# A change to a kernel

A Trainium2 kernel in raw Bass. Each change is traced through the code before it is run; then its result is given, and at the end why.

## The inputs

From the reference program:

~~~python
D_MODEL = 1024
BATCH = 1
SEQ = 256
DEPTH = 4
DEC_BATCH = 8
DEC_SEQ = 1
PAST_LEN = 256
PAGE_SIZE = 128
N_MIXERS = 3
EPS = 1e-6
NEG = -1e30
TINY = 1e-30
D_FF = 2816
CONV_W = 3
HEAD_DIM = 64
NSA_HEADS = 16
NSA_GROUPS = 4
NSA_HPG = NSA_HEADS // NSA_GROUPS
CMP_BLOCK = 32
SEL_BLOCK = 64
CMP_PER_SEL = SEL_BLOCK // CMP_BLOCK
N_SEL = 8
WINDOW = 512
NSA_QB = 64
FORCE_SCORE = 1e4
NSA_QW = NSA_HEADS * HEAD_DIM
NSA_KVW = NSA_GROUPS * 6 * HEAD_DIM
NSA_IN = NSA_QW + NSA_KVW + NSA_HEADS * 3
DIFF_HEADS = 8
DIFF_KV_HEADS = 4
DIFF_REP = DIFF_HEADS // DIFF_KV_HEADS
DIFF_QW = DIFF_HEADS * 2 * HEAD_DIM
DIFF_IN = DIFF_QW + DIFF_KV_HEADS * 4 * HEAD_DIM
DIFF_QB = 128
N_CONV = (DEPTH + 2) // 3
N_NSA = (DEPTH + 1) // 3
N_DIFF = DEPTH // 3
kernel_name = 'hybrid_conv_nsa_diffattn_decoder_step'
_drawn_inputs = setup_inputs
def setup_inputs(seed: int = 0) -> dict:
    key = jax.random.key(seed)
    ks = jax.random.split(key, 24)
    f32 = jnp.float32
    def nrm(k, shape, scale):
        return jax.random.normal(k, shape, f32) * scale
    n_pages = PAST_LEN // PAGE_SIZE
    n_used = DEC_BATCH * n_pages
    n_phys = n_used + (n_used + 3) // 4
    w_buf = min(WINDOW, PAST_LEN)
    page_table = jax.random.permutation(ks[6], n_phys)[:n_used].reshape(DEC_BATCH, n_pages).astype(jnp.int32)
    return {
        'x_prompt': nrm(ks[0], (BATCH, SEQ, D_MODEL), 1.0),
        'x_sample': nrm(ks[1], (DEC_BATCH, DEC_SEQ, D_MODEL), 1.0),
        'state_conv': nrm(ks[2], (N_CONV, DEC_BATCH, CONV_W - 1, D_MODEL), 1.0),
        'cache_nsa': nrm(ks[3], (N_NSA, n_phys, PAGE_SIZE, NSA_GROUPS, 4 * HEAD_DIM), 1.0),
        'state_nsa_win': nrm(ks[4], (N_NSA, DEC_BATCH, w_buf, NSA_GROUPS, 2 * HEAD_DIM), 1.0),
        'cache_diff': nrm(ks[5], (N_DIFF, n_phys, PAGE_SIZE, DIFF_KV_HEADS, 4 * HEAD_DIM), 1.0),
        'page_table': page_table,
        'norm_g': 1.0 + nrm(ks[7], (DEPTH, 6, D_MODEL), 0.02),
        'ffn_w_in': nrm(ks[8], (DEPTH, 2, D_MODEL, 2 * D_FF), D_MODEL ** -0.5),
        'ffn_w_out': nrm(ks[9], (DEPTH, 2, D_FF, D_MODEL), D_FF ** -0.5),
        'conv_w_in': nrm(ks[10], (N_CONV, D_MODEL, 3 * D_MODEL), D_MODEL ** -0.5),
        'conv_w': nrm(ks[11], (N_CONV, CONV_W, D_MODEL), CONV_W ** -0.5),
        'conv_w_out': nrm(ks[12], (N_CONV, D_MODEL, D_MODEL), D_MODEL ** -0.5),
        'nsa_w_in': nrm(ks[13], (N_NSA, D_MODEL, NSA_IN), D_MODEL ** -0.5),
        'nsa_w_cmp': nrm(ks[14], (N_NSA, 2, CMP_BLOCK, HEAD_DIM), CMP_BLOCK ** -0.5),
        'nsa_w_out': nrm(ks[15], (N_NSA, NSA_QW, D_MODEL), NSA_QW ** -0.5),
        'diff_w_in': nrm(ks[16], (N_DIFF, D_MODEL, DIFF_IN), D_MODEL ** -0.5),
        'diff_lambda': nrm(ks[17], (N_DIFF, 4, HEAD_DIM), 0.1),
        'diff_subln_g': 1.0 + nrm(ks[18], (N_DIFF, 2 * HEAD_DIM), 0.02),
        'diff_w_out': nrm(ks[19], (N_DIFF, DIFF_QW, D_MODEL), DIFF_QW ** -0.5),
    }
def setup_inputs(seed=0):
    import zlib
    import numpy as np
    out = dict(_drawn_inputs(seed))
    spreads = {}
    factors = {}
    for name, (base, spread) in spreads.items():
        noise = np.random.default_rng([zlib.crc32(name.encode()), seed]).standard_normal(out[name].shape)
        drawn = base * np.exp(spread * noise) if base else spread * noise
        out[name] = __import__('jax').numpy.asarray(drawn.astype(out[name].dtype))
    for name, factor in factors.items():
        out[name] = (out[name] * factor).astype(out[name].dtype)
    return out
~~~

## The kernel

This version passes the check below. Parts that the changes do not touch are left out, as marked.

~~~python
import math
from contextlib import ExitStack
import concourse.bass as bass
from concourse import mybir
F32 = mybir.dt.float32
F32R = mybir.dt.float32r
BF16 = mybir.dt.bfloat16
I32 = mybir.dt.int32
ALU = mybir.AluOpType
ACT = mybir.ActivationFunctionType
AX_X = mybir.AxisListType.X
P = 128
D_MODEL = 1024
SEQ = 256
DEC = 8
T = SEQ + DEC
DEPTH = 4
# ... lines 18 to 20 left out
HEAD = 64
GROUPS = 4
CMP_BLOCK = 32
N_CMP = SEQ // CMP_BLOCK
# ... lines 25 to 27 left out
NC = D_MODEL // P
NF = D_FF // P
HC = 4
GT = 4
GC = GT * P
RING = 4
# ... lines 34 to 39 left out
TOK = [(0, P), (P, P), (SEQ, DEC)]
def lam_init(layer):
    return 0.8 - 0.6 * math.exp(-0.3 * layer)
class Group:
    def __init__(self, kind, n, unit0, units, sub, index, tiles=GT):
        self.kind, self.n, self.unit0, self.units, self.sub, self.index, self.tiles = \
# ... lines 46 to 51 left out
    subs, unit, index, attends, convs, hlow = [], 0, 0, 0, 0, 0
# ... lines 53 to 88 left out
def trunk_kernel(nc, x_prompt, x_sample, state_conv, cache_nsa, state_nsa_win, cache_diff, page_table,
# ... lines 90 to 93 left out
    subs, stage_order = make_plan()
    stage_of = {item: n for n, item in enumerate(stage_order)}
    n_norm = DEPTH * 6 * NC
    n_convw = 2 * 3 * NC
    gain_rows = n_norm + n_convw + 1
    cols_b = gain_rows - P
    ctx = ExitStack()
    with ctx:
        base = (nc.sbuf_base + 31) // 32 * 32
        cursor = [base]
        def place(name, shape, dt=F32, at=None):
            size = (math.prod(shape[1:]) * (2 if dt == BF16 else 4) + 31) // 32 * 32
            if at is None:
                at = cursor[0]
                cursor[0] += size
            return nc.alloc_sbuf_tensor_at(name, shape, dt, offset=at)
        def sem(name):
            return ctx.enter_context(nc.semaphore(name))
# ... lines 112 to 126 left out
        arena = cursor[0]
# ... lines 128 to 134 left out
        ident = place("ident", [P, P])
# ... lines 136 to 138 left out
        gains = place("gains", [P, gain_rows])
        conv_state = place("conv_state", [P, NC, 32])
        cmp_w = place("cmp_w", [P, CMP_BLOCK])
        cmp_w_tok = place("cmp_w_tok", [P, P])
        cmp_ok = place("cmp_ok", [P, 2, N_CMP])
        cmp_bias = place("cmp_bias", [P, 2, N_CMP])
# ... lines 145 to 153 left out
        minus_half = place("minus_half", [P, 32])
        pages = place("pages", [1, 16], I32)
        conv_tok = place("conv_tok", [18, D_MODEL], at=cursor[0])
        kv_sample = place("kv_sample", [DEC, NSA_KVW])
        small = place("small", [P, 288])
# ... lines 159 to 161 left out
        gates = small[:, 0:144].rearrange("p (t c) -> p t c", t=3)
        gate_rows = small[:, 144:147]
        lam = small[:, 147:148]
        neg_lam = small[:, 148:149]
# ... lines 166 to 171 stand in the diff
        sub_v, sub_r = small[:, 16:32], small[:, 0:16]
        mx, nmx, esum, coef = (small[:, 176 + 16 * k:192 + 16 * k].rearrange("p (b c) -> p b c", b=4)
                               for k in range(4))
        tok_in = place("tok_in", [P, 3, D_MODEL], at=arena)
        gain_a = place("gain_a", [P, P], at=arena + 12288)
        gain_b = place("gain_b", [cols_b, P], at=arena + 12800)
        state_tok = place("state_tok", [32, D_MODEL], at=arena + 13312)
        cmp_tok = place("cmp_tok", [CMP_BLOCK, P], at=arena + 17408)
        lam_in = place("lam_in", [P, 4, HEAD], at=arena + 17920)
# ... lines 181 to 185 left out
        q_t = place("q_t", [P, NC, T], at=y_at)
        o_tok = place("o_tok", [P, 2, D_MODEL], at=sq_at)
        z_prompt = place("z_prompt", [P, NC, SEQ], at=sq_at)
        k_odd = place("k_odd", [P, GROUPS, 2, SEQ], at=tmp_at)
        kv_t = place("kv_t", [P, NSA_KVT, T], at=arena)
        kv_tok = place("kv_tok", [P, 2, NSA_KVW], at=arena + 12672)
        probs = place("probs", [P, 2, 4, SEQ], at=arena + 24960)
# ... lines 193 to 199 stand in the diff
        cmp_s = place("cmp_s", [P, 2, 16, N_CMP], at=arena + 33152)
        cmp_e = place("cmp_e", [P, 2, 16, N_CMP], at=arena + 34176)
        cmp_m = place("cmp_m", [P, 2, 16], at=arena + 35200)
        cmp_pt = place("cmp_pt", [P, 2, P], at=arena + 36224)
# ... lines 204 to 221 left out
        ps = ctx.enter_context(nc.psum_tensor("ps", [P, 8, 512], F32))
# ... lines 223 to 227 left out
        x_updated = sem("x_updated")
# ... lines 229 to 246 left out
        post_added = sem("post_added")
        y_scaled = sem("y_scaled")
        conv_step = sem("conv_step")
# ... lines 250 to 255 stand in the diff
        pool_step = sem("pool_step")
        init_turned = sem("init_turned")
        init_copied = sem("init_copied")
        x_turned = sem("x_turned")
        lam_exp = sem("lam_exp")
# ... lines 261 to 320 left out
        dve_const = sem("dve_const")
        lam_summed = sem("lam_summed")
# ... lines 323 to 389 left out
        for s in subs:
# ... lines 391 to 394 left out
            if s.kind == "diff":
                a, b = value_home(s)
                homes["diff"] = [place("v_diff_a", [P, 4, 2, GROUPS, P], at=a),
                                 place("v_diff_b", [P, 4, 2, GROUPS, P], at=b)]
        @block.gpsimd
# ... lines 400 to 405 stand in the diff
            fill(tmp[:, 0, 0:256], 0.0)
            fill(tmp[:, 1, 0:256], 0.0)
            fill(tmp[:, 2, 0:32], 0.0)
            fill(mean_col[:, 0:1], 1.0 / D_MODEL)
# ... lines 410 to 415 left out
            pool.wait_ge(pool_step, n[0])
            def select(t, pattern, op, fill, base, mult):
                nc.gpsimd.affine_select(out=t, in_=t, compare_op=op, fill=fill, base=base,
                                        pattern=pattern, channel_multiplier=mult).then_inc(pool_step, 1)
                n[0] += 1
# ... lines 421 to 427 stand in the diff
            copy(causal[:, :], tmp[:, 0, 0:P])
            select(cmp_ok[:, :, :], [[P, 2], [-CMP_BLOCK, N_CMP]], ALU.is_ge, 0.0, -(CMP_BLOCK - 1), 1)
            nc.gpsimd.tensor_scalar(cmp_bias[:, :, :], cmp_ok[:, :, :], -1.0, -NEG, ALU.add, ALU.mult)\
# ... lines 431 to 444 left out
            for norm in range(2 * len(subs)):
                s = subs[norm // 2]
                if norm % 2 == 0:
                    for c in range(1, NC):
# ... lines 449 to 451 left out
                        nc.gpsimd.tensor_tensor(sum_pre[:, :], sum_pre[:, :] if c > 1 else sq[:, 0, :], sq[:, c, :],
                                                ALU.add).then_inc(pre_summed, 1)
                if s.kind == "nsa" and norm % 2:
                    for b in range(s.cache_units):
# ... lines 456 to 461 left out
                        if b < DEC:
                            page = wstage[:, t % RING, :, :].rearrange("p (t g) (h c) -> p t (g h) c", t=2, c=256)
                            keys = page[:, :, :, 128:192]
                        else:
                            keys = wstage[:, t % RING, 0:2, :].rearrange("p t (g c) -> p t g c", g=GROUPS)[:, :, :, 0:HEAD]
                        nc.gpsimd.tensor_copy(k_pairs[:, b % 2, :, :, :], keys).then_inc(keys_paired, 1)
# ... lines 468 to 474 left out
                if s.kind == "diff" and norm % 2:
                    pool.wait_ge(sub_var, 1)
                    nc.gpsimd.tensor_tensor(sub_r, sub_v, minus_half[:, 0:16], ALU.pow).then_inc(sub_rs, 1)
# ... lines 478 to 481 left out
                nc.gpsimd.tensor_tensor(rs[:, :], var[:, :], minus_half[:, 0:3], ALU.pow).then_inc(rs_ready, 1)
# ... lines 483 to 488 left out
        def _(act):
            split = [0]
            def split_to(upto):
                while split[0] < upto:
                    u = split[0]
                    t = stage_of["w", u]
                    act.wait_ge(loaded[t % RING], 32 * (t // RING + 1))
                    if u >= RING:
                        act.wait_ge(unit_used, u - RING + 1)
                    n, cols = unit_shape[u]
                    nc.scalar.activation(w_high_ring[:, u % RING, 0:n, 0:cols], wstage[:, t % RING, 0:n, 0:cols],
                                         ACT.Copy).then_inc(w_high, 1)
                    split[0] += 1
            def ffn_drain(gate, piece, chunk):
                act.wait_ge(gate_scaled, gate)
# ... lines 504 to 511 stand in the diff
            def attend(s):
# ... lines 513 to 518 stand in the diff
                    nc.scalar.activation(gates[0:DEC, 2, :], g_ps[0:DEC, 2, :], ACT.Tanh, scale=0.5)\
                        .then_inc(gates_tanh, 1)
                act.wait_ge(conv_stored, 16 * stores["conv_stored"])
                for n, (tt, j) in enumerate(BATCHES[kind]):
                    rows_n = TOK[tt][1]
                    dst = kv_tok[:, tt, 512 * j:512 * j + 512] if tt < 2 else kv_sample[:, 512 * j:512 * j + 512]
                    act.wait_ge(tok_turned, b0 + n + 1)
                    nc.scalar.activation(dst, ps[0:rows_n, n % 6, :], ACT.Copy).then_inc(tok_copied, 1)
# ... lines 527 to 539 left out
                if kind == "nsa":
# ... lines 541 to 545 left out
                    nc.scalar.activation(cmp_e[:, :, :, :], cmp_s[:, :, :, :], ACT.Exp, scale=SCALE).then_inc(cmp_exp, 1)
# ... lines 547 to 553 left out
                def keep_values(b):
# ... lines 555 to 558 left out
                    if kind == "diff":
                        dst, src = homes["diff"][b // 4][:, b % 4, :, :, :], page[:, :, :, 128:256]
                    elif b < DEC:
                        dst, src = homes["sel"][:, b, :, :, :], page[:, :, :, 192:256]
# ... lines 563 to 565 left out
                    nc.scalar.activation(dst, src, ACT.Copy).then_inc(cache_kept, 1)
# ... lines 567 to 571 left out
                for n in range(len(tasks) + 1):
                    if kind == "nsa" and n == DEC:
                        copy_scores(0)
                    if n < len(tasks):
                        m, keys = n0 + n, P * (tasks[n][0] + 1)
# ... lines 577 to 612 left out
                else:
                    act.wait_ge(z_turned, 1)
                    z = ps[:, 0:4, :].rearrange("p a (b t) -> p (a b) t", b=2)
# ... lines 616 to 627 stand in the diff
                    split_to(s.ins[0].end + 2)
                    ffn_drain(gates0 + 1, pieces0 + 1, slice(0, 2))
                    u0 = split[0]
# ... lines 631 to 685 left out
        def _(dve):
            V = nc.vector
            split = [0]
            def low_part(u, n, cols):
                V.tensor_tensor(w_low_ring[:, u % RING, 0:n, 0:cols],
                                wstage[:, stage_of["w", u] % RING, 0:n, 0:cols],
                                w_high_ring[:, u % RING, 0:n, 0:cols].bitcast(F32), ALU.subtract).then_inc(w_low, 1)
            def split_to(upto):
                while split[0] < upto:
                    u = split[0]
                    dve.wait_ge(w_high, u + 1)
                    low_part(u, *unit_shape[u])
                    split[0] += 1
            steps = {}
            def chain(ins, signal):
                steps[signal.name] = steps.get(signal.name, 0) + 1
                ins.then_inc(signal, 1)
                dve.wait_ge(signal, steps[signal.name])
# ... lines 704 to 719 left out
            def norm_var(norm):
                dve.wait_ge(stats_done, norm + 1)
                b = norm_bank(norm)
                V.tensor_scalar(var[:, 0:2], ps[:, b, 0:2], EPS, None, ALU.add).then_inc(var_ready, 1)
                V.tensor_scalar(var[0:DEC, 2:3], ps[0:DEC, b, 2:3], EPS, None, ALU.add).then_inc(var_ready, 1)
            def norm_copy(s):
                dve.wait_ge(bcast_done, 2 * s.i + 1)
                V.tensor_copy(r_pre[:, :], ps[:, norm_bank(2 * s.i), 8:8 + T]).then_inc(rstd_ready, 1)
                dve.wait_ge(rstd_ready, s.i + 1)
            def low_x(s, c):
                dve.wait_ge(x_updated, NC * s.i + c + 1)
                dve.wait_ge(x_high, NC * s.i + c + 1)
# ... lines 732 to 769 stand in the diff
            def conv_filter(s, c):
                for dst, taps in ((y[:, c, 0:SEQ], [u_prompt[:, c, j:j + SEQ] for j in range(3)]),
                                  (y[:, c, SEQ:T], [u_sample[:, c, j, :] for j in range(3)])):
                    chain(V.tensor_scalar(dst, taps[0], conv_tap(s, 0, c), None, ALU.mult), conv_step)
# ... lines 774 to 776 left out
            def drain(s, g):
                dve.wait_ge(unit_used, g.end)
                if g.kind in ("q", "kv"):
                    dst = (q_t if g.kind == "q" else kv_t)
# ... lines 781 to 785 left out
                elif g.kind == "conv_cv":
# ... lines 787 to 794 left out
                    dve.wait_ge(psum_drained, g.index + 1)
# ... lines 796 to 808 left out
                elif g.kind == "conv_b":
# ... lines 810 to 813 left out
                    dve.wait_ge(psum_drained, g.index + 1)
# ... lines 815 to 818 left out
            def attend(s):
                kind = s.kind
                n0, tasks = task0[kind], TASKS[kind]
                def step(ins):
                    chain(ins, att_step)
                def decode_queries():
                    src = q_t[:, :, SEQ:T]
                    dst = q_dec[:, :].rearrange("p (b c k) -> p c b k", b=DEC, k=2)
                    if kind == "diff":
                        step(V.memset(q_dec[:, :], 0.0))
                        step(V.tensor_copy(dst[0:64, :, :, 0], src[0:64]))
                        V.tensor_copy(dst[64:128, :, :, 1], src[64:128]).then_inc(dec_q, 1)
                    else:
                        step(V.memset(q_pair[:, :], 0.0))
                        step(V.tensor_copy(dst[0:64, :, :, 0], src[0:64]))
                        step(V.tensor_copy(dst[0:64, :, :, 1], src[64:128]))
                        by_pair = lambda t: t.rearrange("p (j e h) -> p j e h", e=2, h=4)
# ... lines 836 to 841 stand in the diff
                    step(V.tensor_tensor(cmp_prod[:, :, :, :],
                                         groups_t[:, :, 0, 0:SEQ].rearrange("p g (n l) -> p g n l", l=CMP_BLOCK),
# ... lines 844 to 850 stand in the diff
                    V.tensor_copy(k_odd[64:128, :, 1, :], groups_t[0:64, :, 2, 0:SEQ]).then_inc(keys_odd, 1)
                    dve.wait_ge(gates_tanh, 2)
                    for t, n in ((slice(0, 2), P), (slice(2, 3), DEC)):
                        V.tensor_scalar(gates[0:n, t, :], gates[0:n, t, :], 0.5, 0.5, ALU.mult, ALU.add)\
                            .then_inc(gates_ready, 1)
                    dve.wait_ge(cmp_turned, 1)
                    V.tensor_tensor(vc_diag[:, :, :], ps[:, 6, 0:HEAD].unsqueeze(1).broadcast_to([P, 16, HEAD]),
# ... lines 858 to 868 stand in the diff
                        .then_inc(cmp_shifted, 1)
                    dve.wait_ge(cmp_exp, 1)
                    step(V.tensor_tensor(cmp_e[:, :, :, :], cmp_e[:, :, :, :],
# ... lines 872 to 879 left out
                def task_max(n):
                    m, keys = n0 + n, P * (tasks[n][0] + 1)
# ... lines 882 to 887 left out
                def task_mix(n):
                    m, (qt, br, g) = n0 + n, tasks[n]
                    keys = P * (qt + 1)
# ... lines 891 to 901 left out
                    else:
                        step(V.tensor_scalar(cf[:, 2:4], cf[:, 2:4], lam, -1.0, ALU.mult, ALU.mult))
                        step(mix())
                        V.tensor_tensor(maps[:, 0:2, :], maps[:, 0:2, :], maps[:, 2:4, :], ALU.add).then_inc(at_mixed, 1)
                def task_add(n):
                    m, (qt, br, g) = n0 + n, tasks[n]
                    dve.wait_ge(at_pv, m + 1)
                    if kind == "diff":
                        V.tensor_copy(o_tok[:, qt, 256 * g:256 * g + 256], ps[:, 6, 0:256]).then_inc(at_scaled, 1)
# ... lines 911 to 1003 left out
                else:
# ... lines 1005 to 1019 left out
                    V.tensor_scalar(s_mx[0][0:64, :], ps[0:64, 6, 0:1], EPS, None, ALU.add).then_inc(sub_var, 1)
# ... lines 1021 to 1025 left out
            for s in subs:
# ... lines 1027 to 1031 left out
                if s.kind == "ffn":
                    gates0, pieces0, g1 = s.ffn * (NF // 2), s.h_before, s.ins[1]
                    ffn_drain(s.ins[0].set, s.ins[0].end, s.ins[0].index, gates0, pieces0, slice(0, 2))
                    u0 = split[0]
                    with dve.Fori(0, (NF // 2 - 1) // 2) as i:
                        for k in range(2):
# ... lines 1038 to 1041 left out
                            ffn_drain(s.ins[1 + k].set, i * 4 + s.ins[1 + k].end, i * 2 + (g1.index + k), i * 2 + (gates0 + 1 + k),
# ... lines 1043 to 1053 left out
                V.tensor_reduce(sum_post[:, :], sq[:, 0:GT, :].rearrange("p c t -> p t c"),
                                AX_X, ALU.add).then_inc(psum_drained, 1)
                dve.wait_ge(psum_drained, s.outs[0].index + 1)
# ... lines 1057 to 1071 left out
                for c in range(NC):
                    dve.wait_ge(y_scaled, NC * s.i + c + 1)
                    V.tensor_tensor(x[:, c, :], x[:, c, :], y[:, c, :], ALU.add).then_inc(x_updated, 1)
# ... lines 1075 to 1078 left out
                if s.i + 1 < len(subs):
                    dve.wait_ge(x_updated, NC * (s.i + 2))
                    low_x(subs[s.i + 1], NC - 1)
        @block.tensor
        def _(pe):
            MM = nc.tensor.matmul
            TR = nc.tensor.transpose
# ... lines 1086 to 1098 left out
            def norm_bcast(norm):
                pe.wait_ge(rs_ready, 3 * (norm + 1))
                b = norm_bank(norm)
                for tt, (t0, n) in enumerate(TOK):
                    out = ps[:, b, 8 + t0:8 + t0 + n]
                    MM(out, rs_hi[0:n, tt:tt + 1].broadcast_to([n, P]), ident_r[0:n, 0:n], start=(tt == 0), stop=False,
                       skip_group_check=True)
                    mm = MM(out, rs_lo[0:n, tt:tt + 1].broadcast_to([n, P]), ident_r[0:n, 0:n], start=False, stop=True,
                            skip_group_check=True)
# ... lines 1108 to 1113 stand in the diff
                    pe.wait_ge(w_low, u + 1)
                    if second and k == 0:
                        for tile in range(GT):
# ... lines 1117 to 1122 left out
                    else:
                        for j in range(HC):
# ... lines 1125 to 1135 left out
                                            stop=(c == NC - 1))
                                continue
                            for tile in range(g.tiles):
# ... lines 1139 to 1159 stand in the diff
                pe.wait_ge(psum_drained, s.ins[-1].index + 1)
                if kind == "nsa":
                    for tt, (t0, n) in enumerate(TOK):
                        mm = TR(ps[0:n, 7, P * tt:P * tt + P], gate_t1[:, t0:t0 + n], ident[:, :])
                    mm.then_inc(gates_turned, 1)
                for n, (tt, j) in enumerate(BATCHES[kind]):
                    t0, rows_n = TOK[tt]
# ... lines 1167 to 1171 left out
                pe.wait_ge(tok_copied, b0 + len(BATCHES[kind]))
                if kind == "nsa":
                    pe.wait_ge(cmp_keys, 1)
# ... lines 1175 to 1187 stand in the diff
                    for qt in range(2):
                        mm = TR(ps[:, 7, P * qt:P * qt + P], cmp_e[:, qt, :, :].rearrange("p h n -> p (h n)"), ident[:, :])
                    mm.then_inc(cmp_pt_done, 1)
                    pe.wait_ge(cmp_pt_copied, 1)
                    pe.wait_ge(cmp_vals, 1)
                    for c in range(NC):
                        mm = MM(ps[:, c // 2, 256 * (c % 2):256 * (c % 2) + 256],
                                vc_diag[:, 2 * c:2 * c + 2, :].rearrange("p h d -> p (h d)"),
                                cmp_pt[:, :, :].rearrange("p t q -> p (t q)"), start=True, stop=True,
                                skip_group_check=True)
# ... lines 1198 to 1200 left out
                def task_scores(n):
# ... lines 1202 to 1204 left out
                    keys = P * (qt + 1)
                    for i in range(4):
                        odd, a = i // 2, i % 2
# ... lines 1208 to 1211 left out
                        bank, col = 2 * (m % 2) + odd, 256 * a
                        MM(ps[:, bank, col:col + keys], q_t[64 * odd:64 * odd + 64, 2 * g + a, P * qt:P * qt + P], k,
                           start=(a == 0), stop=False, skip_group_check=True)
                    for i in range(4):
                        bank, col = 2 * (m % 2) + i // 2, 256 * (i % 2) + P * qt
                        mm = MM(ps[:, bank, col:col + P], ident_b[:, :], causal[:, :], start=False, stop=True,
                                skip_group_check=True)
                    mm.then_inc(at_scores, 1)
                def task_turn(n):
# ... lines 1221 to 1224 left out
                    for i in range(4 if kind == "nsa" else 2):
                        for kt in range(qt + 1):
                            col = 256 * (i % 2) + P * kt
# ... lines 1228 to 1251 left out
                    tiles = [(q, 0), (q, 1)] if kind == "nsa" else [(q // 2, 2 * (q % 2)), (q // 2, 2 * (q % 2) + 1)]
# ... lines 1253 to 1361 left out
                if kind == "nsa":
                    pe.wait_ge(kc_copied, 1)
                    MM(ps[:, 4, 0:256], q_dec[0:64, :], kc_dec[0:64, :], start=True, stop=False, skip_group_check=True)
                    MM(ps[:, 4, 0:256], ident_b[:, :], own_cmp[:, :, :].rearrange("p j n -> p (j n)"),
                       start=False, stop=True, skip_group_check=True).then_inc(dec_scores, 1)
# ... lines 1367 to 1379 left out
                else:
# ... lines 1381 to 1387 left out
                    MM(ps[0:64, 6, 0:1], o_dec[:, 0:64], mean_col[:, 1:2], start=True, stop=True).then_inc(sub_stats, 1)
# ... lines 1389 to 1391 left out
            for s in subs:
# ... lines 1393 to 1395 left out
                pe.wait_ge(psum_drained, g0.index)
                norm_stats(2 * s.i, sum_pre)
                group_units(s, g1)
                if s.kind == "ffn":
                    with pe.Fori(0, (NF // 2 - 3) // 2) as i:
                        for k in range(2):
                            g = s.ins[2 + k]
                            pe.wait_ge(psum_drained, i * 2 + (g.index - 1))
# ... lines 1404 to 1418 left out
                for g in s.outs:
                    pe.wait_ge(psum_drained, g.index - 1)
# ... lines 1421 to 1442 left out
                pe.wait_ge(psum_drained, s.outs[1].index + 1)
# ... lines 1444 to 1446 left out
                if s.kind == "conv":
                    pe.wait_ge(conv_gathered, s.conv + 1)
                    b = 4 * s.outs[0].set
                    pe.wait_ge(psum_drained, s.outs[0].index + 1)
# ... lines 1451 to 1454 left out
            pe.wait_ge(x_updated, NC * (len(subs) + 1))
            for c in range(6):
                tt, half = c // 2, c % 2
                t0, n = TOK[tt]
                for j in range(4):
                    mm = TR(ps[0:n, c, P * j:P * j + P], x[:, 4 * half + j, t0:t0 + n], ident[:, :])
# ... lines 1461 to 1483 stand in the diff
                kind, n = stage_order[t - RING]
                if kind == "w":
                    sp.wait_ge(w_low, n + 1)
                else:
                    if n < 2 * DEC:
                        sp.wait_ge(keys_paired, n + 1)
                    else:
                        sp.wait_ge(cache_turned, pieces_to(n))
                    sp.wait_ge(cache_kept, n + 1)
                    if n < DEC:
                        sp.wait_ge(cache_prod, n + 1)
            def load(t, *parts):
                for dst, src in parts:
                    sp.dma_start(dst, src).then_inc(loaded[t % RING], 16)
            def chunks(t, w, k0, n, c0, cols=GC):
# ... lines 1499 to 1505 left out
            for s in subs:
# ... lines 1507 to 1524 left out
                if s.kind == "ffn":
                    load_in(s.ins[0])
                    load_in(s.ins[1])
                    g2 = s.ins[2]
                    cols = w_in.rearrange("(c p) (m n) -> m p c n", p=P, n=256)
                    with sp.Fori(0, (NF // 2 - 3) // 2) as i:
                        for k in range(4):
                            t0 = stage_of["w", g2.unit0 + k]
                            sp.wait_ge(w_low, i * 4 + (g2.unit0 + k - RING + 1))
                            for half, off in ((0, 0), (1, NF // 2)):
                                m = i * 2 + (2 + k // 2 + off)
                                sp.dma_start(wstage[:, t0 % RING, :, 256 * half:256 * half + 256],
                                             cols[bass.ds(m, 1), :, HC * (k % 2):HC * (k % 2) + HC, :]
                                             .rearrange("m p c n -> (m p) c n")).then_inc(loaded[t0 % RING], 16)
# ... lines 1539 to 1548 left out
                for g, k in outs[:2]:
                    load_out(g, k)
                if s.cache_units:
# ... lines 1552 to 1558 stand in the diff
                        for pg in range(N_PAGES):
                            page = sp.value_load(pages[0:1, 2 * b + pg:2 * b + pg + 1], min_val=0,
                                                 max_val=cache.shape[0] - 1)
# ... lines 1562 to 1564 left out
                    for b in range(DEC if s.kind == "nsa" else 0):
# ... lines 1566 to 1568 left out
                        for kt in range(2):
                            sp.dma_start(wstage[:, t % RING, kt, :], win[:, kt, :]).then_inc(loaded[t % RING], 16)
# ... lines 1571 to 1576 left out
            for signal in (gates_out, tok_stored, conv_stored, win_moved, y_stored):
                sp.wait_ge(signal, 16 * stores[signal.name])
# ... lines 1579 to 1599 left out
~~~

## The check

Each version is built for the chip and then run in the instruction-level simulator with its race detector on. The run must end, and the outputs must be finite and agree with the reference within bounds. A version can fail by a data race, a semaphore race, a deadlock, NaN or inf, wrong values, a read of memory that it has not written, or a refusal by the build. The simulator fills memory that was never written with NaN and refuses most reads of bytes that still belong to an earlier tile.

## Change 1, to the kernel above

~~~diff
--- before.py
+++ after.py
@@ -166,6 +166,7 @@
         even_row = small[:, 149:150]
         dec_sign = small[:, 150:151]
         s_mx, s_nmx, s_sum, s_coef = ([small[:, 161 + 3 * k + r:162 + 3 * k + r] for r in range(3)] for k in range(4))
+        warm = small[:, 151:152]
         lam_s = small[:, 156:158]
         lam_e = small[:, 158:160]
         sub_gain = small[:, 160:161]
@@ -193,7 +194,7 @@
         probs_t = place("probs_t", [P, 2, 4, 2, P], at=arena + 33152)
         vc_diag = place("vc_diag", [P, 16, HEAD], at=arena + 41344)
         kc_t = place("kc_t", [P, GROUPS, N_CMP], at=arena + 45440)
-        kc_odd = place("kc_odd", [P, GROUPS, N_CMP], at=arena + 45568)
+        kc_diag = place("kc_diag", [P, GROUPS, 2, N_CMP], at=arena + 45440 + 640)
         vc_rep = place("vc_rep", [P, GROUPS, 4, N_CMP], at=arena + 45696)
         gate_t1 = place("gate_t1", [P, T], at=sq_at)
         cmp_prod = place("cmp_prod", [P, GROUPS, N_CMP, CMP_BLOCK], at=arena + 24960)
@@ -250,6 +251,10 @@
         conv_gathered = sem("conv_gathered")
         conv_turned = sem("conv_turned")
         conv_copied = sem("conv_copied")
+        ident_ready = sem("ident_ready")
+        gains_loaded = sem("gains_loaded")
+        gains_turned = sem("gains_turned")
+        gains_copied = sem("gains_copied")
         small_loaded = sem("small_loaded")
         xs_loaded = sem("xs_loaded")
         consts_ready = sem("consts_ready")
@@ -400,6 +405,9 @@
         def _(pool):
             fill = lambda t, v: nc.gpsimd.memset(t, v).then_inc(pool_step, 1)
             fill(ident[:, :], 0.0)
+            pool.wait_ge(pool_step, 1)
+            nc.gpsimd.affine_select(out=ident[:, :], in_=ident[:, :], compare_op=ALU.not_equal, fill=1.0, base=0,
+                                    pattern=[[-1, P]], channel_multiplier=1).then_inc(ident_ready, 1)
             fill(cmp_ok[:, :, :], 1.0)
             fill(head_of_row[:, :], 1.0)
             fill(block_of_row[:, :], 1.0)
@@ -421,7 +429,7 @@
                 pool.wait_ge(pool_step, n[0])
             def copy(dst, src):
                 nc.gpsimd.tensor_copy(dst, src).then_inc(consts_ready, 1)
-            select(ident[:, :], [[-1, P]], ALU.not_equal, 1.0, 0, 1)
+            pool.wait_ge(ident_ready, 1)
             copy(ident_b[:, :], ident[:, :])
             copy(ident_r[:, :], ident[:, :])
             select(tmp[:, 0, 0:P], [[-1, P]], ALU.is_ge, NEG, 0, 1)
@@ -504,8 +512,8 @@
                 nc.scalar.activation(tanh_t, gate_t, ACT.Tanh, scale=0.5).then_inc(tanh_done, 1)
                 act.wait_ge(h_full, piece)
                 nc.scalar.activation(h_hi[:, chunk, :], prod_t, ACT.Copy).then_inc(h_high, 1)
-            def new_x(s):
-                for c in range(NC):
+            def new_x(s, chunks=range(NC)):
+                for c in chunks:
                     act.wait_ge(x_updated, NC * s.i + c + 1)
                     nc.scalar.activation(x_hi[:, c, :], x[:, c, :], ACT.Copy, scale=pre_gain(s, c)).then_inc(x_high, 1)
                     nc.scalar.activation(sq[:, c, :], x[:, c, :], ACT.Square).then_inc(x_squared, 1)
@@ -513,6 +521,8 @@
                 kind = s.kind
                 tiles, b0, n0 = KV_TILES[kind], batch0[kind], task0[kind]
                 if kind == "nsa":
+                    act.wait_ge(lam_summed, 2)
+                    nc.scalar.activation(lam_e, lam_s, ACT.Exp).then_inc(lam_exp, 1)
                     act.wait_ge(gates_turned, 1)
                     g_ps = ps[:, 7, 0:3 * P].rearrange("p (t c) -> p t c", t=3)[:, :, P - 48:P]
                     nc.scalar.activation(gates[:, 0:2, :], g_ps[:, 0:2, :], ACT.Tanh, scale=0.5).then_inc(gates_tanh, 1)
@@ -616,12 +626,23 @@
                 nc.scalar.activation(h_hi[:, 0:NC, 0:SEQ], z, ACT.Copy, scale=scale).then_inc(z_high, 1)
                 act.wait_ge(dec_placed, s.attend + 1)
                 nc.scalar.activation(h_hi[:, 0:NC, SEQ:T], z_dec[:, :, :], ACT.Copy, scale=scale).then_inc(z_high, 1)
-            act.wait_ge(small_loaded, 192)
+            act.wait_ge(pool_step, 12)
+            nc.scalar.activation(warm, minus_half[:, 0:1], ACT.Exp)
+            act.wait_ge(xs_loaded, 32)
+            small_in = lambda dst, src: act.dma_start(dst, src).then_inc(small_loaded, 16)
+            small_in(lam_in[:, :, :].rearrange("p a d -> p (a d)"),
+                     diff_lambda.rearrange("a b d -> a (b d)").broadcast_to([P, 4 * HEAD]))
+            small_in(state_tok[:, :], state_conv.rearrange("v b s n -> (v b s) n"))
+            small_in(cmp_tok[:, :].rearrange("l (k d) -> l k d", k=2), nsa_w_cmp[0].rearrange("k l d -> l k d"))
+            for n in range(4):
+                small_in(cmp_w_tok[32 * n:32 * n + 32, :].rearrange("l (k d) -> l k d", k=2),
+                         nsa_w_cmp[0].rearrange("k l d -> l k d"))
+            small_in(pages[:, :], page_table.rearrange("(a b) n -> a (b n)", a=1))
+            split_to(1)
+            act.wait_ge(gains_copied, 1)
+            new_x(subs[0], range(0, 4))
             split_to(2)
-            act.wait_ge(lam_summed, 2)
-            nc.scalar.activation(lam_e, lam_s, ACT.Exp).then_inc(lam_exp, 1)
-            act.wait_ge(init_copied, 5)
-            new_x(subs[0])
+            new_x(subs[0], range(4, NC))
             for s in subs:
                 if s.kind == "ffn":
                     gates0, pieces0 = s.ffn * (NF // 2), s.h_before
@@ -732,38 +753,38 @@
                 V.scalar_tensor_tensor(out=x_lo[:, c, :], in0=x[:, c, :], scalar=pre_gain(s, c),
                                        in1=x_hi[:, c, :].bitcast(F32), op0=ALU.mult, op1=ALU.subtract)\
                     .then_inc(x_low, 1)
-            dve.wait_ge(small_loaded, 192)
+            def copy_x(c):
+                dve.wait_ge(x_turned, c + 1)
+                V.tensor_copy(x[:, c, :], ps[:, c % 7, 0:T]).then_inc(x_updated, 1)
+            for c in range(NC - 1):
+                copy_x(c)
+            dve.wait_ge(gains_turned, 1)
+            V.tensor_copy(gains[:, :], ps[:, 7, 0:gain_rows]).then_inc(gains_copied, 1)
+            copy_x(NC - 1)
+            dve.wait_ge(gains_copied, 1)
+            halves = gains[:, 0:n_norm].rearrange("p (l j c) -> p l j c", l=DEPTH, j=6)
+            V.tensor_scalar(halves[:, :, 1, :], halves[:, :, 1, :], 0.5, None, ALU.mult).then_inc(gains_copied, 1)
+            V.tensor_scalar(halves[:, :, 5, :], halves[:, :, 5, :], 0.5, None, ALU.mult).then_inc(gains_copied, 1)
+            dve.wait_ge(gains_copied, 3)
+            split_to(1)
+            for c in range(4):
+                low_x(subs[0], c)
+            split_to(2)
+            for c in range(4, NC):
+                low_x(subs[0], c)
+            dve.wait_ge(init_turned, 1)
+            V.tensor_copy(cmp_w[:, :], ps[:, 4, 256:288]).then_inc(init_copied, 1)
+            V.tensor_copy(conv_state[:, :, :], ps[:, 5, 0:256].rearrange("p (c r) -> p c r", c=NC))\
+                .then_inc(init_copied, 1)
+            dve.wait_ge(small_loaded, 128)
             dve.wait_ge(consts_ready, 6)
             V.tensor_tensor(lam_p[:, :, :], lam_in[:, 0:4:2, :], lam_in[:, 1:4:2, :], ALU.mult).then_inc(lam_summed, 1)
             dve.wait_ge(lam_summed, 1)
             V.tensor_reduce(lam_s, lam_p[:, :, :], AX_X, ALU.add).then_inc(lam_summed, 1)
             V.tensor_reduce(even_row, even_tmp[:, :], AX_X, ALU.max).then_inc(dve_const, 1)
             steps["dve_const"] = 1
-            dve.wait_ge(init_turned, 1)
-            V.tensor_copy(gains[:, :], ps[:, 0, 0:gain_rows]).then_inc(init_copied, 1)
-            V.tensor_copy(cmp_w[:, :], ps[:, 0, 256:288]).then_inc(init_copied, 1)
-            V.tensor_copy(conv_state[:, :, :], ps[:, 1, 0:256].rearrange("p (c r) -> p c r", c=NC))\
-                .then_inc(init_copied, 1)
-            dve.wait_ge(init_copied, 3)
-            halves = gains[:, 0:n_norm].rearrange("p (l j c) -> p l j c", l=DEPTH, j=6)
-            V.tensor_scalar(halves[:, :, 1, :], halves[:, :, 1, :], 0.5, None, ALU.mult).then_inc(init_copied, 1)
-            V.tensor_scalar(halves[:, :, 5, :], halves[:, :, 5, :], 0.5, None, ALU.mult).then_inc(init_copied, 1)
-            dve.wait_ge(init_copied, 5)
-            dve.wait_ge(lam_exp, 1)
-            chain(V.tensor_tensor(lam, lam_e[:, 0:1], lam_e[:, 1:2], ALU.subtract), dve_const)
-            chain(V.tensor_scalar(lam, lam, lam_init(2), None, ALU.add), dve_const)
-            chain(V.tensor_scalar(dec_sign, lam, 1.0, None, ALU.add), dve_const)
-            chain(V.tensor_tensor(dec_sign, dec_sign, even_row, ALU.mult), dve_const)
-            chain(V.tensor_tensor(dec_sign, dec_sign, lam, ALU.subtract), dve_const)
-            chain(V.tensor_scalar(sub_gain, gains[:, gain_rows - 1:gain_rows], 1.0 - lam_init(2), None, ALU.mult),
-                  dve_const)
-            for c in range(NC):
-                dve.wait_ge(x_turned, c + 1)
-                V.tensor_copy(x[:, c, :], ps[:, c, 0:T]).then_inc(x_updated, 1)
-            split_to(2)
-            for c in range(NC):
-                dve.wait_ge(x_updated, NC)
-                low_x(subs[0], c)
+            dve.wait_ge(lam_summed, 2)
+            dve.wait_ge(dve_const, 1)
             def conv_tap(s, j, c):
                 k = n_norm + (3 * s.conv + j) * NC + c
                 return gains[:, k:k + 1]
@@ -836,6 +857,15 @@
                         step(V.tensor_copy(by_pair(q_pair[0:64, :])[:, :, 0, :], by_pair(q_dec[0:64, :])[:, :, 0, :]))
                         V.tensor_copy(by_pair(q_pair[64:128, :])[:, :, 1, :], by_pair(q_dec[0:64, :])[:, :, 1, :])\
                             .then_inc(dec_q, 1)
+                if kind == "nsa":
+                    dve.wait_ge(lam_exp, 1)
+                    chain(V.tensor_tensor(lam, lam_e[:, 0:1], lam_e[:, 1:2], ALU.subtract), dve_const)
+                    chain(V.tensor_scalar(lam, lam, lam_init(2), None, ALU.add), dve_const)
+                    chain(V.tensor_scalar(dec_sign, lam, 1.0, None, ALU.add), dve_const)
+                    chain(V.tensor_tensor(dec_sign, dec_sign, even_row, ALU.mult), dve_const)
+                    chain(V.tensor_tensor(dec_sign, dec_sign, lam, ALU.subtract), dve_const)
+                    chain(V.tensor_scalar(sub_gain, gains[:, gain_rows - 1:gain_rows], 1.0 - lam_init(2), None, ALU.mult),
+                          dve_const)
                 dve.wait_ge(psum_drained, s.ins[-1].index + 1)
                 if kind == "nsa":
                     groups_t = kv_t[:, :, :].rearrange("p (g k) t -> p g k t", k=3)
@@ -844,7 +874,9 @@
                                          cmp_w[:, :].unsqueeze(1).unsqueeze(1).broadcast_to(
                                              [P, GROUPS, N_CMP, CMP_BLOCK]), ALU.mult))
                     step(V.tensor_reduce(kc_t[:, :, :], cmp_prod[:, :, :, :], AX_X, ALU.add))
-                    step(V.tensor_copy(kc_odd[64:128, :, :], kc_t[0:64, :, :]))
+                    step(V.memset(kc_diag[:, :, :, :], 0.0))
+                    step(V.tensor_copy(kc_diag[0:64, :, 0, :], kc_t[0:64, :, :]))
+                    step(V.tensor_copy(kc_diag[64:128, :, 1, :], kc_t[0:64, :, :]))
                     V.tensor_copy(vc_rep[64:128, :, :, :], kc_t[64:128, :, :].unsqueeze(2).broadcast_to(
                         [64, GROUPS, 4, N_CMP])).then_inc(cmp_keys, 1)
                     V.tensor_copy(k_odd[64:128, :, 0, :], groups_t[0:64, :, 1, 0:SEQ]).then_inc(keys_odd, 1)
@@ -858,11 +890,9 @@
                                     head_of_row[:, :].unsqueeze(2).broadcast_to([P, 16, HEAD]), ALU.mult)\
                         .then_inc(cmp_vals, 1)
                     dve.wait_ge(cmp_scores, 1)
-                    for qt in range(2):
-                        step(V.tensor_tensor(
-                            cmp_s[:, qt, :, :].rearrange("p (a k) n -> p a k n", k=2),
-                            ps[:, 4:6, 64 * qt:64 * qt + 64].rearrange("p k (a n) -> p a k n", n=N_CMP),
-                            cmp_bias[:, qt, :].unsqueeze(1).unsqueeze(1).broadcast_to([P, 8, 2, N_CMP]), ALU.add))
+                    step(V.tensor_tensor(cmp_s[:, :, :, :],
+                                         ps[:, 4, 0:256].rearrange("p (q h n) -> p q h n", q=2, n=N_CMP),
+                                         cmp_bias[:, :, :].unsqueeze(2).broadcast_to([P, 2, 16, N_CMP]), ALU.add))
                     step(V.tensor_reduce(cmp_m[:, :, :], cmp_s[:, :, :, :], AX_X, ALU.max))
                     m_all = cmp_m[:, :, :].unsqueeze(3).broadcast_to([P, 2, 16, N_CMP])
                     V.tensor_tensor(cmp_s[:, :, :, :], cmp_s[:, :, :, :], m_all, ALU.subtract)\
@@ -1108,6 +1138,9 @@
                 mm.then_inc(bcast_done, 1)
             def group_units(s, g):
                 first_of_sub, second = g is s.ins[0], g is s.ins[1]
+                if g.index == 1:
+                    pe.wait_ge(init_copied, 2)
+                    pe.wait_ge(gains_copied, 1)
                 if g.index >= 2:
                     pe.wait_ge(psum_drained, g.index - 1)
                 for k, u in enumerate(range(g.unit0, g.end)):
@@ -1139,21 +1172,27 @@
                                 mm = products(4 * g.set + tile, u, j, tile, x_hi[:, c, :], x_lo[:, c, :],
                                               c == 0, c == NC - 1)
                     mm.then_inc(unit_used, 1)
-            pe.wait_ge(small_loaded, 192)
+            def turn_x(c):
+                for tt, (t0, n) in enumerate(TOK):
+                    mm = TR(ps[:, c % 7, t0:t0 + n], tok_in[0:n, tt, c * P:c * P + P], ident[0:n, 0:n])
+                mm.then_inc(x_turned, 1)
+            pe.wait_ge(ident_ready, 1)
+            pe.wait_ge(xs_loaded, 32)
+            for c in range(NC - 1):
+                turn_x(c)
+            pe.wait_ge(gains_loaded, 64)
+            TR(ps[:, 7, 0:P], gain_a[:, :], ident[:, :])
+            TR(ps[:, 7, P:P + cols_b], gain_b[:, :], ident[0:cols_b, 0:cols_b]).then_inc(gains_turned, 1)
+            pe.wait_ge(x_updated, 1)
+            turn_x(NC - 1)
+            pe.wait_ge(x_updated, NC - 1)
+            pe.wait_ge(small_loaded, 128)
+            TR(ps[:, 4, 256:288], cmp_tok[:, :], ident[0:32, 0:32])
+            for c in range(NC):
+                mm = TR(ps[:, 5, 32 * c:32 * c + 32], state_tok[:, c * P:c * P + P], ident[0:32, 0:32])
+            mm.then_inc(init_turned, 1)
+            pe.wait_ge(x_updated, NC)
             pe.wait_ge(consts_ready, 6)
-            TR(ps[:, 0, 0:P], gain_a[:, :], ident[:, :])
-            TR(ps[:, 0, P:P + cols_b], gain_b[:, :], ident[0:cols_b, 0:cols_b])
-            TR(ps[:, 0, 256:288], cmp_tok[:, :], ident[0:32, 0:32])
-            for c in range(NC):
-                mm = TR(ps[:, 1, 32 * c:32 * c + 32], state_tok[:, c * P:c * P + P], ident[0:32, 0:32])
-            mm.then_inc(init_turned, 1)
-            pe.wait_ge(xs_loaded, 32)
-            pe.wait_ge(init_copied, 3)
-            for c in range(NC):
-                for tt, (t0, n) in enumerate(TOK):
-                    mm = TR(ps[:, c, t0:t0 + n], tok_in[0:n, tt, c * P:c * P + P], ident[0:n, 0:n])
-                mm.then_inc(x_turned, 1)
-            pe.wait_ge(x_updated, NC)
             def attend(s):
                 kind = s.kind
                 n0, b0, tasks = task0[kind], batch0[kind], TASKS[kind]
@@ -1175,13 +1214,11 @@
                     TR(ps[:, 6, 0:HEAD], vc_rep[64:128, :, :, :].rearrange("p g h n -> p (g h n)"),
                        ident[64:128, 64:128]).then_inc(cmp_turned, 1)
                     for qt in range(2):
-                        for h in range(16):
-                            g, odd = h // 4, h % 2
-                            keys = kc_odd[64:128, g, :] if odd else kc_t[0:64, g, :]
-                            col = 64 * qt + N_CMP * (h // 2)
-                            mm = MM(ps[:, 4 + odd, col:col + N_CMP],
-                                    q_t[64 * odd:64 * odd + 64, h // 2, P * qt:P * qt + P], keys,
-                                    start=(qt == 0 and h < 2), stop=True, skip_group_check=True)
+                        for c in range(NC):
+                            col = P * qt + 2 * N_CMP * c
+                            mm = MM(ps[:, 4, col:col + 2 * N_CMP], q_t[:, c, P * qt:P * qt + P],
+                                    kc_diag[:, c // 2, :, :].rearrange("p k n -> p (k n)"), start=True, stop=True,
+                                    skip_group_check=True)
                     mm.then_inc(cmp_scores, 1)
                     pe.wait_ge(cmp_probs, 1)
                     pe.wait_ge(gates_tanh, 2)
@@ -1461,23 +1498,14 @@
                 mm.then_inc(y_turned, 1)
         @block.sync
         def _(sp):
-            sp.dma_start(pages[:, :], page_table.rearrange("(a b) n -> a (b n)", a=1)).then_inc(small_loaded, 16)
-            g2 = norm_g.rearrange("l j (c p) -> (l j c) p", p=P)
-            sp.dma_start(gain_a[:, :], g2[0:P, :]).then_inc(small_loaded, 16)
-            sp.dma_start(gain_b[0:n_norm - P, :], g2[P:n_norm, :]).then_inc(small_loaded, 16)
-            sp.dma_start(gain_b[n_norm - P:cols_b - 1, :], conv_w.rearrange("v j (c p) -> (v j c) p", p=P))\
-                .then_inc(small_loaded, 16)
-            sp.dma_start(gain_b[cols_b - 1:cols_b, :], diff_subln_g).then_inc(small_loaded, 16)
-            sp.dma_start(state_tok[:, :], state_conv.rearrange("v b s n -> (v b s) n")).then_inc(small_loaded, 16)
-            sp.dma_start(cmp_tok[:, :].rearrange("l (k d) -> l k d", k=2), nsa_w_cmp[0].rearrange("k l d -> l k d"))\
-                .then_inc(small_loaded, 16)
-            for n in range(4):
-                sp.dma_start(cmp_w_tok[32 * n:32 * n + 32, :].rearrange("l (k d) -> l k d", k=2),
-                             nsa_w_cmp[0].rearrange("k l d -> l k d")).then_inc(small_loaded, 16)
-            sp.dma_start(lam_in[:, :, :].rearrange("p a d -> p (a d)"),
-                         diff_lambda.rearrange("a b d -> a (b d)").broadcast_to([P, 4 * HEAD])).then_inc(small_loaded, 16)
             sp.dma_start(tok_in[:, 0:2, :], x_prompt[0].rearrange("(t p) n -> p t n", p=P)).then_inc(xs_loaded, 16)
             sp.dma_start(tok_in[0:DEC, 2, :], x_sample.rearrange("b t n -> (b t) n")).then_inc(xs_loaded, 16)
+            g2 = norm_g.rearrange("l j (c p) -> (l j c) p", p=P)
+            sp.dma_start(gain_a[:, :], g2[0:P, :]).then_inc(gains_loaded, 16)
+            sp.dma_start(gain_b[0:n_norm - P, :], g2[P:n_norm, :]).then_inc(gains_loaded, 16)
+            sp.dma_start(gain_b[n_norm - P:cols_b - 1, :], conv_w.rearrange("v j (c p) -> (v j c) p", p=P))\
+                .then_inc(gains_loaded, 16)
+            sp.dma_start(gain_b[cols_b - 1:cols_b, :], diff_subln_g).then_inc(gains_loaded, 16)
             def slot_free(t):
                 if t < RING:
                     return
@@ -1552,7 +1580,7 @@
                     cache = cache_nsa[0] if s.kind == "nsa" else cache_diff[0]
                     cv = cache.rearrange("g p h n -> g p (h n)")
                     if s.kind == "nsa":
-                        sp.wait_ge(small_loaded, 192)
+                        sp.wait_ge(small_loaded, 128)
                     for b in range(DEC):
                         t = stage_of["c", s.cache0 + b]
                         slot_free(t)
~~~

### Trace

1. The hunks, in order.
   - `warm` is a new column 151 of `small`.
   - `kc_odd` goes; `kc_diag` [P,4,2,8] is placed at `arena + 45440 + 640`, with `vc_rep` still at `arena + 45696`.
   - Four new semaphores appear: `ident_ready`, `gains_loaded`, `gains_turned`, `gains_copied`.
   - Pool makes `ident` first and signals `ident_ready`; its old `select` goes.
   - `new_x` takes a chunk range.
   - ACT's lambda `Exp` moves into the nsa `attend`.
   - ACT's start issues eight small DMAs and interleaves `split_to` with `new_x`.
   - DVE's start copies x and gains in a new order; the lambda chain moves into `attend`.
   - DVE builds `kc_diag`; the compressed-score add becomes one instruction on bank 4.
   - PE: new start waits in `group_units`, new transposes in banks 0 to 7, compressed scores with `kc_diag`.
   - SP: x loads come first, then gains on their own semaphore; the pages wait falls from 192 to 128.

2. `warm`. The printed neighbours in `small` are 149, 150, then 156 to 160 and 161 to 172. Column 151 collides with none of them. ACT writes it and no printed line reads it. Its input `minus_half[:, 0:1]` is guarded by `act.wait_ge(pool_step, 12)`; the fill of `minus_half` lies in left-out lines, so its place among the first twelve is not shown.

3. Pool. `fill(ident)` raises `pool_step` to 1, the wait holds for 1, then the select raises `ident_ready`. The removed `select` also took its `n[0] += 1` with it, and the new one does not touch `pool_step`, so both sides of the later count lose one. `ident_b` and `ident_r` copies stand behind `pool.wait_ge(ident_ready, 1)`. Count agrees.

4. PE start, banks. `turn_x(0..6)` writes banks 0 to 6 after `ident_ready` and `xs_loaded` 32. Gains go to bank 7: 128 columns plus `cols_b` = 241 - 128 = 113, within 512. `turn_x(7)` takes bank 0. Could it meet the DVE read of bank 0? `pe.wait_ge(x_updated, 1)` stands before it, and chunk 0's copy is the first increment. The init transposes use banks 4 and 5 behind `x_updated >= 7`, so chunks 4 and 5 are already read. The Trainium skill (PSUM) says two engines in one bank and quadrant collide; here every handover has a wait.

5. Later users of those banks. Group 0 follows `x_updated >= 8`, which covers bank 0. Group index 1 waits for `init_copied` 2 and `gains_copied` 1, covering banks 4, 5 and 7. `norm_stats` precedes group 1, and `norm_bank` is left out; if it is bank 7, `gains_copied` reaches PE through `new_x` and `x_high`.

6. Start-up cycle? DVE: copies 0 to 6 need `x_turned`; gains need `gains_turned`; copy 7 needs `x_turned` 8, which PE reaches after `x_updated` 1. ACT: `split_to(1)`, `gains_copied` 1, `new_x` 0 to 3, `split_to(2)`, `new_x` 4 to 7. DVE mirrors it: `split_to(1)` on `w_high` 1, `low_x` 0 to 3 on `x_high` 1 to 4, then `split_to(2)` and 4 to 7. PE's init transposes need `small_loaded` 128 from ACT's DMAs, issued before its `split_to(1)`. No engine waits on a later step of its waiter.

7. Gains halving against ACT. `new_x` may read `gains` after the first `gains_copied` while DVE halves `halves[:, :, 1, :]` and `[:, :, 5, :]`. Layer 0 occupies columns 0 to 47; j=1 is 8 to 15, j=5 is 40 to 47. The first subblock's pre gain is a separate j, though `pre_gain` itself is left out. DVE's own `low_x` waits for `gains_copied` 3.

8. Small loads. `lam_in`, `state_tok`, `cmp_tok`, four `cmp_w_tok` pieces and `pages` make 8 DMAs, 8 × 16 = 128, matching the three printed waits. Gains: `gain_a` plus three `gain_b` parts, 4 × 16 = 64, matching PE. A total is the safe value, as the Trainium skill on DMA says only the full count means landed.

9. Lambda. `lam_summed` reaches 2 at DVE start; ACT in nsa `attend` raises `lam_exp` first thing; DVE waits there for it before `psum_drained`. `steps["dve_const"] = 1` matches the one increment, so the chain waits for 2 through 7. Diff, which uses `lam`, comes after nsa. Closed.

10. Compressed-score shapes. For qt=0, c=0 the columns are 0 to 15; c=7: 112 to 127; qt=1, c=7: 240 to 255. One bank suffices, and 128 rows of `q_t` contract with a block-diagonal operand, so column k holds head 2c+k. The DVE view `(q h n)` matches that order. `start=True` on every matmul clears bits, not data, and nothing accumulates, so earlier columns survive. DVE takes one PSUM input.

11. Placement of `kc_diag`. Its size is 4·2·8·4 = 256 bytes, start 45440 + 640 = 46080, end 46336. `vc_rep` is 4·4·8·4 = 512 bytes from 45696, end 46208. Do they share bytes? Yes: 46080 to 46208, which is 128 bytes. In `kc_diag` (64 bytes per group) that is groups 0 and 1; in `vc_rep` (128 bytes per group) it is group 3. The old `kc_odd` ended at 45696 exactly.

12. Are the two alive at once? DVE order is memset of `kc_diag`, `kc_diag[0:64, :, 0, :]`, `kc_diag[64:128, :, 1, :]`, each a `step` with a wait, then `V.tensor_copy(vc_rep[64:128, :, :, :], ...)` with `cmp_keys`. The last write covers partitions 64 to 127 of the shared bytes. PE waits for `cmp_keys` 1, then reads `kc_diag[:, c // 2, :, :]`. So for c = 0 to 3 rows 64 to 127 hold group 3's compressed values: both the block meant to be zero (k=0) and the block meant to hold keys (k=1).

13. Consequence. For heads 0 to 7 even scores become q_even·kc plus q_odd·vc(group 3), and odd scores q_odd·vc(group 3). Groups 2 and 3 sit at 46208 to 46336 and stay right. `vc_rep` itself is written last, so its transpose is right. The writes are all ordered by `step` and `cmp_keys`, so no race arises from this. Every byte was written and finite, so no NaN. The kernel overlays buffers by explicit offset throughout (`tok_in` and `kv_t` both at `arena`), so an overlap alone is no refusal.

14. Forecast. The bad keys reach `cmp_s`, the softmax and the compressed branch of half the heads, and then the residual stream; the error is of the order of the scores themselves. This happens on every schedule, while the unseen points in steps 2, 5 and 7 are only possible. The run should end with finite outputs that miss the reference.

Verdict before the run: it gives wrong values (chance of passing: 4 in 100).

### Result

The version read memory that it had not written, or went out of bounds.

~~~text
RuntimeError: Attempt to read data for sbuf tensor kc_diag_108 (id: 65) accessed memory that's potentially conflicting with
  - vc_rep_109 (line 109, 
~~~

## Trying a fix

Step 11 found this fault: the message names `kc_diag_108` read over bytes of `vc_rep_109`, the shared 46080 to 46208. Step 13 wrongly ruled out a refusal. The message is cut. `kc_diag` needs 256 bytes clear of live buffers; `cmp_prod` is dead after its reduce, while the space past 46208 is unprinted.

~~~diff
--- before.py
+++ after.py
@@ -195,5 +195,5 @@
         vc_diag = place("vc_diag", [P, 16, HEAD], at=arena + 41344)
         kc_t = place("kc_t", [P, GROUPS, N_CMP], at=arena + 45440)
-        kc_diag = place("kc_diag", [P, GROUPS, 2, N_CMP], at=arena + 45440 + 640)
+        kc_diag = place("kc_diag", [P, GROUPS, 2, N_CMP], at=arena + 24960)
         vc_rep = place("vc_rep", [P, GROUPS, 4, N_CMP], at=arena + 45696)
         gate_t1 = place("gate_t1", [P, T], at=sq_at)
~~~

`kc_diag` takes 24960 to 25216, inside `cmp_prod`, whose last printed read is the `tensor_reduce` that a `step` completes before the memset. `probs` reuses the bytes only for tasks, whose scores PE issues after the compressed matmuls. `vc_rep` no longer touches it. The remaining risk is a left-out buffer in that range during the longer lifetime, or a second fault behind the refusal in the reordered start. Both look less likely than a pass. Chance of passing: 85 in 100.

The patched version passed the check.

The run confirms that the overlap was the only fault the check met; the patched version was not run on a chip. The patch cures it by a new address and adds no wait. `kc_diag` can no longer share time with `cmp_prod` or `probs`. That `probs` is written only after the compressed-score matmuls rests on left-out lines. Moving `vc_rep` clear of `kc_diag` would be another place to mend.

## Why change 1 failed

The deciding rule stands under "The check": the simulator refuses most reads of bytes that still belong to an earlier tile. Before the change `kc_odd` ended exactly where its neighbour began, so write order did not matter.

A chip would be harmed: by the code's order, rows 64 to 127 of groups 0 and 1 would hold group 3 values in place of zeros and keys, giving wrong scores for heads 0 to 7 (not run).

The trace in hindsight. Steps 11 and 12 reached the cause. Step 13 went wrong in turning it into an outcome. "Every byte was written and finite, so no NaN" and "an overlap alone is no refusal" hold as far as they go, but they test only for NaN and a refusal by the build. The step left out the simulator's refusal of a read over bytes that another buffer has taken, which is the order that step 12 had already set down. The deliberate overlays such as `tok_in` and `kv_t` are no counterexample: sharing an address differs from reading an old buffer after a newer one has written its bytes. The patched version shares an address with `cmp_prod` in the same way and passes.

Step 14 and the verdict inherited the error. They were right that the version fails, but it stopped at a read and did not end with finite outputs that miss the reference.

To carry over. When a change places a new buffer by explicit offset, add its size and compare both ends with the neighbours that are live between its write and its read. If a neighbour is written over shared bytes in between, expect this simulator, which refuses most such reads, to refuse the read before any value can be compared.
